# A change to a kernel

A Trainium2 kernel in Tile. Each change is traced through the code before it is run; then its result is given, and at the end why.

## The inputs

From the reference program:

~~~python
D_MODEL = 1024
BATCH = 1
SEQ = 256
DEPTH = 1
CHUNK = 64
GLA_HEADS = 4
GLA_DK = 64
GLA_DV = 128
GLA_GATE_RANK = 16
GLA_TAU = 16.0
ATT_HEADS = 8
ATT_DH = 64
IDX_HEADS = 8
IDX_DH = 32
TOPK_MAX = 256
Q_BLOCK = CHUNK
REL_BUCKETS = 32
REL_MAX_DIST = 128
N_GROUPS = 4
EXPERTS_PER_GROUP = 8
N_EXPERTS = N_GROUPS * EXPERTS_PER_GROUP
EXPERT_TOPK = 2
D_EXPERT = 128
EPS = 1e-6
GLA_QK_W = GLA_HEADS * GLA_DK
GLA_V_W = GLA_HEADS * GLA_DV
ATT_W = ATT_HEADS * ATT_DH
IDX_Q_W = IDX_HEADS * IDX_DH
SPLITS = (GLA_QK_W, GLA_QK_W, GLA_V_W, GLA_V_W, GLA_GATE_RANK, ATT_W, ATT_W, ATT_W, IDX_Q_W, IDX_DH, IDX_HEADS, D_MODEL, D_MODEL)
D_IN = 2 * GLA_QK_W + 2 * GLA_V_W + GLA_GATE_RANK + 3 * ATT_W + IDX_Q_W + IDX_DH + IDX_HEADS + 2 * D_MODEL
DEPTH_2 = 2
N_A_LAYERS = DEPTH_2 // 2
N_B_LAYERS = DEPTH_2 - N_A_LAYERS
D_FF = 2816
D_RNN = 1344
N_LRU_BLOCKS = 16
LRU_BLOCK = D_RNN // N_LRU_BLOCKS
CONV_WIDTH = 4
LRU_C = 8.0
N_HEADS = 16
HEAD_DIM = 64
Q_BLOCK_2 = 128
def setup_inputs(seed=0):
    out = dict(first_inputs(seed))
    for name, value in second_inputs(seed + 1).items():
        if name != "x":
            out[name + "_2"] = value
    return out
def setup_inputs(seed=0):
    import zlib
    import numpy as np
    out = dict(_drawn_inputs(seed))
    spreads = {}
    factors = {'g_gla': 4.161,
     'g_q': 8.0,
     'g_k': 8.0,
     'b_re': 8.0,
     'rg_b_a_2': 21.656,
     'rg_b_x_2': 8.0,
     'rel_bias': 3.267,
     'b_rg': 6.391,
     'ffn1_post_g_2': 2.727,
     'ffn2_post_g_2': 3.395,
     'kv_norm_g_2': 2.914}
    for name, (base, spread) in spreads.items():
        noise = np.random.default_rng([zlib.crc32(name.encode()), seed]).standard_normal(out[name].shape)
        drawn = base * np.exp(spread * noise) if base else spread * noise
        out[name] = jnp.asarray(drawn.astype(out[name].dtype))
    for name, factor in factors.items():
        out[name] = (out[name] * factor).astype(out[name].dtype)
    return out
~~~

## The kernel

This version passes the check below. Parts that the changes do not touch are left out, as marked.

~~~python
import math
from contextlib import ExitStack
import numpy as np
import concourse.bass as bass
import concourse.tile as tile
from concourse import mybir
F32 = mybir.dt.float32
FR = mybir.dt.float32r
I32 = mybir.dt.int32
ALU = mybir.AluOpType
AF = mybir.ActivationFunctionType
AX = mybir.AxisListType
PSUM = bass.MemoryType.PSUM
D = 1024
T = 256
FF = 2816
NJ = FF // 256
RNN = 1344
RT = 11
RP = RT * 128
BLK = 84
FA = (2, 2)
TAIL = {('ffn1', 0): 4, ('ffn2', 0): 4, ('ffn1', 1): 3, ('ffn2', 1): 4}
EPS = 1e-6
NEG = -1.0e30
FILL = -3.0e38
MARK = -3.3e38
PAIRS = [(m, k) for m in range(RT) for k in range(RT)
# ... lines 29 to 31 left out
SP = np.cumsum([0, 256, 256, 512, 512, 16, 512, 512, 512, 256, 32, 8, 1024, 1024])
(QA, KA, VA, RA, ALR, QB, KB, VB, QI, KI, WI, GA, GB) = [int(v) for v in SP[:-1]]
def _cols(w, c0, n=256):
    return w.reshape(8, 128, -1)[:, :, c0:c0 + n].transpose(1, 0, 2).reshape(128, -1)
def _rows(w, r0, nk):
    return w[r0:r0 + 128 * nk].reshape(nk, 128, -1).transpose(1, 0, 2).reshape(128, -1)
def _rows4(w, c0):
    return w.reshape(4, 128, 1024)[:, :, c0:c0 + 512].transpose(1, 0, 2).reshape(128, -1)
def _bucket():
    rel = np.arange(-255, 257)
    n = np.abs(rel)
    nf = np.maximum(n, 1).astype(np.float32)
    large = 8 + (np.log(nf / np.float32(8)) / np.float32(math.log(16)) * np.float32(8)).astype(np.int32)
    large = np.minimum(large, 15)
    return np.where(rel > 0, 16, 0) + np.where(n < 8, n, large)
def constants():
# ... lines 48 to 61 left out
    ]
    cst = np.ascontiguousarray(np.concatenate([np.asarray(a, np.float32) for a in parts], 1))
    oh = np.ascontiguousarray((np.arange(32)[:, None] == _bucket()[None, :]).astype(np.float32))
    return cst, oh, np.eye(128, dtype=np.float32)
C_ID, C_LT, C_TS, C_TI, C_CI, C_CA, C_AD, C_IO, C_ON, C_W4, C_W8, C_GO = (
    0, 128, 256, 384, 512, 514, 642, 770, 1282, 1410, 1414, 1422)
BG = ['g_mix', 'g_ffn', 'kv_norm_g_2'] + [f'{n}{l}' for l in range(2) for n in (
    'ffn1_pre_g_2', 'ffn1_post_g_2', 'mix_pre_g_2', 'mix_post_g_2', 'ffn2_pre_g_2', 'ffn2_post_g_2')]
def pack(i):
    i = {k: np.asarray(v) for k, v in i.items()}
    w = i['w_in'][0]
    z = lambda *s: np.zeros(s, np.float32)
    ch = []
    for j in range(2):
# ... lines 76 to 79 left out
    ch.append(_cols(misc, 0))
    for c0, n in ((KA, 1), (VA, 2), (QA, 1), (RA, 2), (QB, 2), (KB, 2)):
        for j in range(n):
            ch.append(_cols(w, c0 + 256 * j))
    for nm, c0 in (('w_br_gla', GA), ('w_br_att', GB)):
# ... lines 85 to 95 left out
    def ffn(n, l):
        g, u, d = (i[f'{n}_w_{s}_2'][l] for s in ('gate', 'up', 'down'))
        for j in range(NJ):
            ch.append(_cols(g, 256 * j))
            ch.append(_cols(u, 256 * j))
            if 2 <= j < NJ + 2 - TAIL[n, l]:
                ch.append(_rows(d, 256 * (j - 2), 2))
        for j in range(NJ - TAIL[n, l], NJ):
            ch.append(_rows(d, 256 * j, 2))
# ... lines 105 to 140 left out
    cst, oh, idn = constants()
    def rt(v):
        v = v.reshape(-1, RNN)
        v = np.concatenate([v, z(v.shape[0], RP - RNN)], 1)
        return v.reshape(-1, RT, 128).transpose(2, 0, 1).reshape(128, -1)
    par = np.concatenate([rt(i['rg_conv_w_2'][0]), rt(i['rg_conv_b_2'][0]), rt(i['rg_b_a_2'][0]),
                          rt(i['rg_b_x_2'][0]), rt(i['rg_lambda_2'][0])], 1)
    bg = np.stack([i[n].reshape(-1) if n in i else i[n[:-1]][int(n[-1])] for n in BG])
    bs = np.concatenate([i['b_rg'][0], i['b_re'][0], i['b_fgate_2']])[None]
    out = {
# ... lines 151 to 153 left out
        'gc': np.stack([i['g_gla'][0], np.tile(i['g_q'][0], 2), np.tile(i['g_k'][0], 2)], 1),
# ... lines 155 to 161 left out
def build(tc, A, out, dbg=None, stop=None, lookback=(5, 8, 8)):
    nc = tc.nc
    dbg = dbg or (lambda name, ap: None)
    with ExitStack() as ctx:
        _build(tc, nc, A, out, dbg, stop, lookback, ctx)
def _build(tc, nc, A, out, dbg, stop, wbufs, ctx):
    E = ctx.enter_context
    V, S, G, PE = nc.vector, nc.scalar, nc.gpsimd, nc.tensor
    cp = E(tc.tile_pool(name="cp", bufs=1))
    mm = E(tc.tile_pool(name="mm", bufs=2, space=PSUM))
    wr = E(tc.tile_pool(name="wr", bufs=wbufs[0]))
    wh = E(tc.tile_pool(name="wh", bufs=wbufs[1]))
    wl = E(tc.tile_pool(name="wl", bufs=wbufs[2]))
    sm = E(tc.tile_pool(name="sm", bufs=4))
    tp = E(tc.tile_pool(name="tp", bufs=3))
    gp = E(tc.tile_pool(name="gp", bufs=2))
    xp = E(tc.tile_pool(name="xp", bufs=1))
    dr = E(tc.tile_pool(name="dr", bufs=1, space=bass.MemoryType.DRAM))
    def pm(tag="A"):
        return mm.tile([128, 512], F32, name="ps" + tag)
    def wide(tag):
        return [pm(tag), pm(tag)]
    def half(tag="half"):
        return tp.tile([128, 512], F32, name=tag, bufs={"half": 3, "hA": 4, "hC": 4}[tag])
    def accs2():
        return [[pm("C"), pm("C")], [pm("D"), pm("D")]]
    def bcast_rows(ap, n):
        return bass.AP(tensor=ap.tensor, offset=ap.offset, ap=[[0, 128], [1, n]])
    ci = [0]
    class Chunk:
        def __init__(self, nk, eng="AVAV", pool=None):
# ... lines 193 to 196 left out
            for q in range(2):
                hi = (pool or wh).tile([128, 1024], FR, name="hi")
                lo = (pool or wl).tile([128, 1024], FR, name="lo")
                rq = wr.tile([128, 1024], F32, name="raw")
# ... lines 201 to 205 left out
                (V if eng[2 * q + 1] == "V" else G).tensor_tensor(lo, rq, hi.bitcast(F32), op=ALU.subtract)
                self.t.append(tuple(z.rearrange("p (k n) -> p k n", k=self.per) for z in (hi, lo)))
        def at(self, k, c0, n):
            return tuple(z[:, k % self.per, c0:c0 + n] for z in self.t[k // self.per])
    class Plain:
        def __init__(self, hi, lo):
            self.t = (hi, lo)
        def at(self, k, c0, n):
            return tuple(z[:, k, c0:c0 + n] for z in self.t)
    def split(hi, lo, src):
        S.copy(hi, src)
        V.tensor_tensor(lo, src, hi.bitcast(F32), op=ALU.subtract)
    def mm3(o, a, b, first, last):
        PE.matmul(o, a[0], b[0], start=first, stop=False)
        PE.matmul(o, a[0], b[1], start=False, stop=False)
        PE.matmul(o, a[1], b[0], start=False, stop=last)
    def mmf(o, a, b, first=True, last=True):
        PE.matmul(o, a, b, start=first, stop=last)
    def turn(o, a, eye):
        if eye is idt:
            PE.transpose(o, a, idt)
        else:
            mmf(o, a, eye)
    def ix(w, *s):
        return tuple(q[s] for q in w)
    h = cp.tile([128, 2, D], F32, name="h")
    xr = A['x'].rearrange("(a p) d -> p a d", p=128)
    idt = cp.tile([128, 128], F32, name="idt")
    nc.sync.dma_start(h[:, 0], xr[:, 0])
    cst = cp.tile([128, A['cst'].shape[1]], F32, name="cst")
    mhalf = cp.tile([128, 8], F32, name="mhalf")
    V.memset(mhalf, -0.5)
    S.activation(sm.tile([128, 8], F32, name="m8"), mhalf, AF.Square)
    flip = cst[:, C_ID:C_ID + 128]
    ones = cst[:, C_ON:C_ON + 128]
    def gain(name):
        t = gp.tile([128, D], F32, name="g")
        nc.sync.dma_start(t, bcast_rows(A['bg'][BG.index(name):BG.index(name) + 1], D))
        return t
    def rsq(y, v, n):
        G.tensor_tensor(y, v, mhalf[:, 0:n], op=ALU.pow)
    def rstd(parts, mul=1.0, meanwhile=lambda j: None):
        ss = sm.tile([128, 2], F32, name="ss")
        v = sm.tile([128, 1], F32, name="v")
        y = sm.tile([128, 1], F32, name="y")
        for j, p_ in enumerate(parts):
            junk = tp.tile([128, 512], F32, name="junk", bufs=1)
# ... lines 253 to 260 left out
    def transpose_split(src, dst, tt, k0, ptag="B"):
        p = pm(ptag)
        p4 = p.rearrange("p (k t) -> p k t", k=4)
        for k in range(4):
            PE.transpose(p4[:, k], src[:, k * 128:k * 128 + 128], idt)
        s = (slice(None), slice(k0, k0 + 4), slice(tt * 128, tt * 128 + 128))
        split(dst[0][s], dst[1][s], p4)
    def hnorm(tt):
        return rstd([h[:, tt, 0:512], h[:, tt, 512:1024]])
    def pre_a(tt, gb, r=None):
        parts = []
        for hf in range(2):
            s = slice(hf * 512, hf * 512 + 512)
            o = half()
            V.tensor_tensor(o, h[:, tt, s], gb[:, s], op=ALU.mult)
            parts.append(o)
        r = r or hnorm(tt)
        V.tensor_scalar(parts[0], parts[0], r, None, op0=ALU.mult)
        S.activation(parts[1], parts[1], AF.Copy, scale=r)
        return parts, r
    def pre_b(tt, parts, dst, ptag="B"):
        for hf in range(2):
            transpose_split(parts[hf], dst, tt, hf * 4, ptag)
    def pre(tt, gb, dst):
        pre_b(tt, pre_a(tt, gb)[0], dst)
    def newx(n="x"):
        return xp.tile([128, 8, T], FR, name=n + "h"), xp.tile([128, 8, T], FR, name=n + "l")
    def ws(o, W, c0, x, nk=8):
        for k in range(nk):
            mm3(o, W.at(k, c0, 128), ix(x, slice(None), k), k == 0, k == nk - 1)
    def ts(o, x, tt, W, c0, n, nk=8):
        for k0 in range(0, nk, 4):
            for a, b in ((0, 0), (0, 1), (1, 0)):
                for k in range(k0, k0 + 4):
                    mmf(o, x[a][:, k, tt * 128:tt * 128 + 128], W.at(k, c0, n)[b], a + b + k == 0,
                        a == 1 and k == nk - 1)
    def kchunk(eng="AVAV"):
        return Chunk(8, eng)
    def attend_a(qT_, kT_, g4, qt, bias, op, add=None):
        nk = 128 * (qt + 1)
        ps = [pm("A").rearrange("p (a k) -> p a k", a=2) for _ in range(2)]
        for a in range(2):
            for pq in range(2):
                r0 = 64 * pq
                mmf(ps[pq][:, a, 0:nk], qT_[r0:r0 + 64, g4 * 2 + a, qt * 128:qt * 128 + 128],
                    kT_[r0:r0 + 64, g4 * 2 + a, 0:nk])
        out = []
        for pq in range(2):
            lg = half(("hA", "hC")[pq]).rearrange("p (a k) -> p a k", a=2)[:, :, 0:nk]
            mx = sm.tile([128, 2], F32, name="mx2")
            sr = sm.tile([128, 2], F32, name="sr2")
            for a in range(2):
                V.tensor_tensor_reduce(out=lg[:, a], in0=ps[pq][:, a, 0:nk], in1=bias(pq, a), scale=1.0, scalar=FILL,
                                       op0=op, op1=ALU.max, accum_out=mx[:, a:a + 1])
            if add is None:
                V.tensor_scalar(mx, mx, -1.0, None, op0=ALU.mult)
            else:
                V.tensor_tensor(mx, mx, add(pq), op=ALU.add)
                V.scalar_tensor_tensor(mx, mx, -1.0, add(pq), op0=ALU.mult, op1=ALU.add)
            for a in range(2):
                S.activation(lg[:, a], lg[:, a], AF.Exp, bias=mx[:, a:a + 1], accum_out=sr[:, a:a + 1])
            V.reciprocal(sr, sr)
            for a in range(2):
# ... lines 324 to 326 left out
    def attend_b(lgs, v, g4, qt, out_split, eye, tag="C"):
        nk = 128 * (qt + 1)
        po_ = pm(tag)
        PT = []
        for pq in range(2):
            p = pm("B")
            for kt in range(qt + 1):
                for j in range(2):
                    turn(p[:, (kt * 2 + j) * 128:(kt * 2 + j) * 128 + 128], lgs[pq][:, j, kt * 128:kt * 128 + 128], eye)
            t = half(("hA", "hC")[pq])
            S.copy(t[:, 0:2 * nk], p[:, 0:2 * nk])
            PT.append(t)
        for a in range(2):
            for kt in range(qt + 1):
                for pq in range(2):
                    hh = g4 * 4 + 2 * a + pq
                    r0 = 64 * pq
                    mmf(po_[r0:r0 + 64, a * 128:a * 128 + 128], v[:, kt, hh * 64:hh * 64 + 64],
                        PT[pq][:, (kt * 2 + a) * 128:(kt * 2 + a) * 128 + 128], kt == 0, kt == qt)
        s = (slice(None), slice(g4 * 2, g4 * 2 + 2), slice(qt * 128, qt * 128 + 128))
        split(out_split[0][s], out_split[1][s], po_[:, 0:256].rearrange("p (a q) -> p a q", a=2))
    par = cp.tile([128, A['par'].shape[1]], F32, name="par")
    bs = cp.tile([128, 52], F32, name="bs")
    wrt = cp.tile([128, 8, 36], F32, name="wrt")
    wfh = cp.tile([128, 8, 16], FR, name="wfh")
    wfl = cp.tile([128, 8, 16], FR, name="wfl")
    gb = gain('g_mix')
    nc.sync.dma_start(idt, A['idn'])
    X = newx()
    pre(0, gb, X)
    def late_params():
        nc.scalar.dma_start(wrt.rearrange("p k n -> p (k n)"), A['wr'])
        nc.scalar.dma_start(par, A['par'])
        t = half()[:, 0:128]
        nc.scalar.dma_start(t, A['wf'])
        split(wfh, wfl, t.rearrange("p (k n) -> p k n", k=8))
    with ExitStack() as fctx:
        FE = fctx.enter_context
        fb = FE(tc.tile_pool(name="fb", bufs=1))
        ft = FE(tc.tile_pool(name="ft", bufs=2))
        sb_ = FE(tc.tile_pool(name="sb", bufs=1))
        prod = sb_.tile([128, 8, T], F32, name="prod")
        vb = gp.tile([128, D], F32, name="g").rearrange("p (a n) -> p a n", a=2)
        lctx = ExitStack()
        lb = lctx.enter_context(tc.tile_pool(name="lb", bufs=1))
        todo, side = [], []
        def fill(n=1, m=0):
            for _ in range(n):
                if todo:
                    todo.pop(0)()
                for _ in range(m):
                    if side:
                        side.pop(0)()
        def add_ts(nj, tag, done):
            W, ps = [], []
            for tt in range(2):
                for j in range(nj):
                    def f(tt=tt, j=j):
                        if tt == 0:
                            W.append(kchunk("AVAP"))
                        if j == 0 and (nj == 2 or tt == 0):
                            ps.append(pm(tag))
                        c0 = (j if nj == 2 else tt) * 256
                        ts(ps[-1][:, c0:c0 + 256], X, tt, W[j], 0, 256)
                        if j == nj - 1:
                            done(tt, ps[-1])
                    todo.append(f)
        def add_ws(tag, done):
            st = []
            for m in range(2):
                def f(m=m):
                    if m == 0:
                        st.extend((kchunk(), pm(tag)))
                    ws(st[1][:, m * T:m * T + T], st[0], m * 128, X)
                    if m == 1:
                        done(st[1])
                todo.append(f)
        add_ts(2, "D", lambda tt, p: S.copy(vb[:, tt], p))
        gc = fb.tile([128, 3], F32, name="gc")
        rel = fb.tile([32, 8], F32, name="rel")
        ohb = half("hA")[0:32]
        wal = lb.tile([32, 256], F32, name="wal")
        fill()
        nc.sync.dma_start(h[:, 1], xr[:, 1])
        fill()
        for t, u in ((cst, A['cst']), (bs, bcast_rows(A['bs'], 52)), (gc, A['gc']), (rel, A['rel']), (ohb, A['oh']),
                     (wal, A['wal'])):
            nc.sync.dma_start(t, u)
        late = [todo.pop(0), todo.pop(0)]
        pre(1, gb, X)
        qi = fb.tile([128, 2, T], F32, name="qi")
        add_ws("A", lambda p: S.copy(qi.rearrange("p m t -> p (m t)"), p))
        fill(2)
        kiT = fb.tile([128, T], F32, name="kiT")
        aw = fb.tile([64, T], F32, name="aw")
        V.memset(aw[0:32], 1.0)
        def misc(p):
            S.copy(kiT, p[:, 0:T])
            S.copy(aw[0:16], p[0:16, T:2 * T])
            S.activation(aw[32:64], p[32:64, T:2 * T], AF.Copy, scale=1.0 / 16.0)
        add_ws("A", misc)
        fill(2)
        V.tensor_scalar(gc[:, 1:2], gc[:, 1:2], 0.125, None, op0=ALU.mult)
        todo.extend(late)
        ka = lb.tile([128, 512], F32, name="ka")
        kaps = []
        add_ts(1, "A", lambda tt, p: kaps.append(p))
        va = gp.tile([128, D], F32, name="g").rearrange("p (a n) -> p a n", a=2)
        add_ts(2, "D", lambda tt, p: S.copy(va[:, tt], p))
        qaT = fb.tile([128, 2, T], F32, name="qaT")
        add_ws("D", lambda p: S.activation(qaT.rearrange("p a t -> p (a t)"), p, AF.Copy, scale=0.125))
        sr = []
        def swish(tt, p):
            th = half("hC")
            S.activation(th, p, AF.Tanh, scale=0.5)
            V.scalar_tensor_tensor(th, th, 1.0, p, op0=ALU.add, op1=ALU.mult)
            sr.append(th)
        add_ts(2, "D", swish)
        nrm = {}
        def normed(nm):
            def f(tt, p):
                sq = half("hA")
                S.activation(sq, p, AF.Square)
                s8 = sm.tile([128, 8], F32, name="s8")
                y8 = sm.tile([128, 8], F32, name="y8")
                V.tensor_reduce(s8, sq.rearrange("p (a d) -> p a d", a=8), axis=AX.X, op=ALU.add)
                V.tensor_scalar(s8, s8, 1.0 / 64, EPS, op0=ALU.mult, op1=ALU.add)
                rsq(y8, s8, 8)
                qf = half("hA")
                V.tensor_tensor(qf.rearrange("p (a d) -> p a d", a=8), p.rearrange("p (a d) -> p a d", a=8),
                                y8.rearrange("p (a o) -> p a o", o=1).to_broadcast([128, 8, 64]), op=ALU.mult)
                nrm[nm, tt] = qf
            return f
        add_ts(2, "A", normed("q"))
        add_ts(2, "A", normed("k"))
        def add_gates(get):
            for j in range(4):
                add_ws("D", lambda p, j=j: S.activation(
                    get()[:, 2 * j:2 * j + 2].rearrange("p a t -> p (a t)"), p, AF.Tanh, scale=0.5))
        def add_branch(src, done):
            WB = []
            for j in range(2):
                for m2 in range(2):
                    def f(j=j, m2=m2):
                        if m2 == 0:
                            WB.append(Chunk(4))
                        p = pm("D")
                        for m in range(2):
                            ws(p[:, m * T:m * T + T], WB[j], (m2 * 2 + m) * 128, src, nk=4)
                        done(slice(j * 4 + m2 * 2, j * 4 + m2 * 2 + 2), p)
                    todo.append(f)
        def flat(t, s):
            return t[:, s].rearrange("p a t -> p (a t)")
        yT = (fb.tile([128, 4, T], FR, name="yh"), fb.tile([128, 4, T], FR, name="yl"))
        add_gates(lambda: prod)
        add_branch(yT, lambda s, p: V.scalar_tensor_tensor(flat(prod, s), flat(prod, s), 1.0, p, op0=ALU.add,
                                                           op1=ALU.mult))
        pz = pm("C")
        for tt in range(2):
            mmf(pz[:, tt * 256:tt * 256 + 256], aw[0:32, tt * 128:tt * 128 + 128], wal)
        e = half("hC")
        ls = half("hC")
        S.activation(e, pz, AF.Abs)
        S.activation(e, e, AF.Exp, scale=-1.0)
        S.activation(e, e, AF.Ln, bias=ones[:, 0:1])
        V.scalar_tensor_tensor(ls, pz, 0.0, e, op0=ALU.min, op1=ALU.subtract)
        fill()
        wiT = []
        for tt in range(2):
            p = pm("B")
            PE.transpose(p[:, 0:32], aw[32:64, tt * 128:tt * 128 + 128], idt[32:64, 32:64])
            w_ = fb.tile([128, 8], F32, name=f"wi{tt}")
            V.tensor_copy(w_, p[:, 0:8])
            wiT.append(w_)
        d1 = dr.tile([8, 512], F32, name="d1")
        p = pm("B")
        mmf(p[0:8], rel, ohb)
        bv = half("hA")[0:8]
        S.copy(bv, p[0:8])
        nc.gpsimd.dma_start(d1, bv)
        mb, mneg = [], []
        for qt in range(2):
            nk = 128 * (qt + 1)
            sc = ft.tile([128, 256], F32, name="q", bufs=4)[:, 0:nk]
            for hp in range(4):
                p = pm("AB"[hp % 2]).rearrange("p (a k) -> p a k", a=2)
                for a in range(2):
                    hh = hp + 4 * a
                    r0 = 32 * hp
                    mmf(p[:, a, 0:nk], qi[r0:r0 + 32, hh // 4, qt * 128:qt * 128 + 128], kiT[r0:r0 + 32, 0:nk])
                rl = half("hA").rearrange("p (a k) -> p a k", a=2)
                S.activation(rl[:, :, 0:nk], p[:, :, 0:nk], AF.Relu)
                for a in range(2):
                    hh = hp + 4 * a
                    if hh == 0:
                        V.tensor_scalar(sc, rl[:, a, 0:nk], wiT[qt][:, 0:1], None, op0=ALU.mult)
                    else:
                        V.scalar_tensor_tensor(sc, rl[:, a, 0:nk], wiT[qt][:, hh:hh + 1], sc, op0=ALU.mult, op1=ALU.add)
                if hp % 2:
                    fill()
            V.tensor_tensor(sc[:, nk - 128:nk], sc[:, nk - 128:nk], cst[:, C_AD:C_AD + 128], op=ALU.add)
            dbg(f'sc{qt}', sc)
            m_ = ft.tile([128, 256], F32, name="q", bufs=4)[:, 0:nk]
            def top(sc=sc):
                m8 = sm.tile([128, 8], F32, name="m8")
                V.max(out=m8, in_=sc)
                V.match_replace(out=sc, in_to_replace=m8, in_values=sc, imm_value=MARK)
            side.extend([top] * 8)
            side.append(lambda sc=sc, m_=m_: V.tensor_scalar(m_, sc, -3.2e38, NEG, op0=ALU.is_gt, op1=ALU.mult))
            mneg.append(m_)
        dec = lb.tile([128, 2, 4], F32, name="dec")
        ps, pd = pm("C"), pm("B")
        for tt in range(2):
            mmf(ps[:, tt * 256:tt * 256 + 256], cst[:, C_LT:C_LT + 128], ls[:, tt * 256:tt * 256 + 256])
            for hp in range(2):
                mmf(pd[:, hp * 4 + tt * 2:hp * 4 + tt * 2 + 2], ls[:, tt * 256 + hp * 128:tt * 256 + hp * 128 + 128],
                    cst[:, C_CI:C_CI + 2])
        e2 = half("hC")
        S.activation(e2, ps, AF.Exp, scale=1.0 / 16)
        S.activation(dec.rearrange("p a c -> p (a c)"), pd[:, 0:8], AF.Exp, scale=1.0 / 16)
        V.tensor_tensor(ka, kaps[0], e2, op=ALU.mult)
        fill(4, 2)
        St = []
        for c2 in range(2):
            p = pm("A")
            for c in range(2 * c2, 2 * c2 + 2):
                r0 = 64 * (c % 2)
                q = p[:, (c % 2) * 256:(c % 2) * 256 + 256]
                for hh in range(4):
                    mmf(q[64 * (hh % 2):64 * (hh % 2) + 64, (hh // 2) * 128:(hh // 2) * 128 + 128],
                        ka[r0:r0 + 64, c2 * 256 + hh * 64:c2 * 256 + hh * 64 + 64],
                        va[r0:r0 + 64, c2, hh * 128:hh * 128 + 128])
                St.append(lb.tile([128, 2, 128], F32, name="St", bufs=4))
                for hp in range(2):
                    if c == 0:
                        V.tensor_copy(St[c][:, hp], q[:, hp * 128:hp * 128 + 128])
                    else:
                        V.scalar_tensor_tensor(St[c][:, hp], St[c - 1][:, hp], dec[:, hp, c:c + 1],
                                               q[:, hp * 128:hp * 128 + 128], op0=ALU.mult, op1=ALU.add)
        fill(6, 2)
        pe = [pm("C"), pm("C")]
        for c in range(4):
            for pq in range(2):
                for a in range(2):
                    mmf(pe[pq][64 * (c % 2):64 * (c % 2) + 64, (c // 2) * 256 + a * 128:(c // 2) * 256 + a * 128 + 128],
                        qaT[64 * pq:64 * pq + 64, a, c * 64:c * 64 + 64], St[c][64 * pq:64 * pq + 64, a])
        of = []
        for pq in range(2):
            s4 = sm.tile([128, 4], F32, name="s4")
            y4 = sm.tile([128, 4], F32, name="y4")
            sq = half("hC")
            S.activation(sq, pe[pq], AF.Square)
            V.tensor_reduce(s4, sq.rearrange("p (a d) -> p a d", a=4), axis=AX.X, op=ALU.add)
# ... lines 580 to 587 left out
            of.append(sq)
        fill(2, 2)
        for tt in range(2):
            p = pm("C")
# ... lines 592 to 595 left out
            s = (slice(None), slice(0, 4), slice(tt * 128, tt * 128 + 128))
            S.activation(yT[0][s], p4, AF.Copy, scale=gc[:, 0:1])
            V.scalar_tensor_tensor(yT[1][s], p4, gc[:, 0:1], yT[0][s].bitcast(F32), op0=ALU.mult, op1=ALU.subtract)
        lctx.close()
        gbt = FE(tc.tile_pool(name="sg", bufs=1)).tile([128, 8, T], F32, name="gbt")
        add_gates(lambda: gbt)
        while side:
            side.pop(0)()
        for qt in range(2):
            nk = 128 * (qt + 1)
            p = pm("B")
            mmf(p[:, 0:nk], flip, mneg[qt])
            m_ = fb.tile([128, nk], F32, name=f"mb{qt}")
            S.copy(m_, p[:, 0:nk])
            mb.append(m_)
        qT, kT = [fb.tile([128, 4, T], F32, name=nm + "T") for nm in "qk"]
        def spin(nm, tt):
            qf = nrm[nm, tt]
            p2 = pm("B")
            for k in range(4):
                turn(p2[:, k * 128:k * 128 + 128], qf[:, k * 128:k * 128 + 128], flip if nm == "q" else idt)
            S.activation((qT if nm == "q" else kT)[:, :, tt * 128:tt * 128 + 128], p2.rearrange("p (k t) -> p k t", k=4),
                         AF.Copy, scale=gc[:, 1:2] if nm == "q" else gc[:, 2:3])
        atT = (fb.tile([128, 4, T], FR, name="ath"), fb.tile([128, 4, T], FR, name="atl"))
        order = ((0, 0), (0, 1), (1, 0), (1, 1))
        lgs = {}
        def biases(qt, g4):
            nk = 128 * (qt + 1)
            bts = []
            for pq in range(2):
                bt = ft.tile([128, 2, 256], F32, name="bt")[:, :, 0:nk]
                nc.gpsimd.dma_start(bt, bass.AP(tensor=d1.tensor, offset=d1.offset + 128 - 128 * qt + 512 * (g4 * 4 + pq),
                                                ap=[[1, 128], [1024, 2], [1, nk]]))
                G.tensor_tensor(bt, bt, mb[qt].rearrange("p (o k) -> p o k", o=1).to_broadcast([128, 2, nk]),
                                op=ALU.add)
                bts.append(bt)
            return bts
        def at_a(i):
            bts = biases(*order[i])
            lgs[i] = attend_a(qT, kT, order[i][1], order[i][0], lambda pq, a: bts[pq][:, a], ALU.add)
        def at_b(i):
            attend_b(lgs[i], vb, order[i][1], order[i][0], atT, flip)
# ... lines 638 to 650 left out
        def mixed(s, p):
            t, x0, x1 = flat(gbt, s), flat(mx[0], s), flat(mx[1], s)
            V.scalar_tensor_tensor(t, t, 1.0, p, op0=ALU.add, op1=ALU.mult)
            V.tensor_tensor(t, t, flat(prod, s), op=ALU.add)
            S.activation(x0, t, AF.Copy, scale=0.5)
            V.scalar_tensor_tensor(x1, t, 0.5, x0.bitcast(F32), op0=ALU.mult, op1=ALU.subtract)
# ... lines 657 to 660 left out
    bh = cp.tile([128, 22], F32, name="bh")
    nsp = cp.tile([128, 2, 11], F32, name="nsp")
    with ExitStack() as mctx:
        ME = mctx.enter_context
        mp = ME(tc.tile_pool(name="mp", bufs=1))
        mt = ME(tc.tile_pool(name="mt", bufs=2))
        gb = gain('g_ffn')
        xs = (mp.tile([128, 2, D], FR, name="xsh"), mp.tile([128, 2, D], FR, name="xsl"))
        oh = mp.tile([128, 2, 4], F32, name="oh")
        wi = mp.tile([128, 2, 8], F32, name="wi")
        po = accs2()
        WO = [Chunk(2) for _ in range(4)]
        def w_out(tt, k0, k1):
            for nh in range(2):
                for k in range(k0, k1):
                    mm3(po[tt][nh], ix(mx, slice(None), k, slice(tt * 128, tt * 128 + 128)),
                        WO[k // 2].at(k % 2, nh * 512, 512), k == 0, k == 7)
                if k1 == 8:
                    s = slice(nh * 512, nh * 512 + 512)
                    V.tensor_tensor(h[:, tt, s], po[tt][nh], h[:, tt, s], op=ALU.add)
        def first_max(v, n, w0, o, mval):
            q = mt.tile([128, 8], F32, name="fq")
            qm = sm.tile([128, 1], F32, name="fm")
            V.tensor_reduce(mval, v, axis=AX.X, op=ALU.max)
            V.scalar_tensor_tensor(q[:, 0:n], v, mval, cst[:, w0:w0 + n], op0=ALU.is_equal, op1=ALU.mult)
            V.tensor_reduce(qm, q[:, 0:n], axis=AX.X, op=ALU.max)
            V.tensor_scalar(o, q[:, 0:n], qm, None, op0=ALU.is_equal)
        def col(nm):
            return sm.tile([128, 1], F32, name=nm)
        def route(tt):
# ... lines 691 to 707 left out
            L = mt.tile([128, 36], F32, name="L")
# ... lines 709 to 717 left out
        def weigh(tt, L, gm):
# ... lines 719 to 721 left out
            ex = mt.tile([128, 4], F32, name="ex")
            S.activation(ex, L[:, 0:4], AF.Exp, bias=ng, accum_out=gs)
            el = mt.tile([128, 8], F32, name="el")
# ... lines 725 to 727 left out
            o1 = mt.tile([128, 8], F32, name="o1")
            o2 = mt.tile([128, 8], F32, name="o2")
# ... lines 730 to 743 left out
        r0 = route(0)
# ... lines 745 to 747 left out
        for tt in range(2):
            dbg(f'h1_{tt}', h[:, tt])
        dbg('oh', oh)
        rk = mp.tile([128, 2], F32, name="rk")
        for tt in range(2):
# ... lines 753 to 757 left out
            t4 = mt.tile([128, 4], F32, name="t4")
            V.tensor_tensor(t4, p[:, 0:4], oh[:, tt], op=ALU.mult)
            V.tensor_reduce(rk[:, tt:tt + 1], t4, axis=AX.X, op=ALU.add)
        def choose(g0, first_slot):
            r_ = rk
            if first_slot:
                r_ = mt.tile([128, 2], F32, name="rk2")
                V.tensor_scalar(r_, rk, -float(first_slot), None, op0=ALU.add)
            sel = mt.tile([128, 2, 256], FR, name="sel")
            for tt in range(2):
                V.tensor_scalar(sel[:, tt], cst[:, C_IO + g0 * 128:C_IO + g0 * 128 + 256], r_[:, tt:tt + 1], None,
                                op0=ALU.is_equal)
            return sel, [tuple(mt.tile([128, 8, 128], FR, name=n, bufs=3) for n in ("xgh", "xgl")) for _ in range(2)]
        def gather(sel, xg, part):
            p = pm("B")
            for k in range(2):
                for tt in range(2):
                    for q in range(2):
                        k0 = (part * 2 + k) * 128
                        mmf(p[:, k * 256:k * 256 + 256], xs[q][:, tt, k0:k0 + 128], sel[:, tt], tt + q == 0, tt + q == 2)
            s = slice(part * 2, part * 2 + 2)
            for g in range(2):
                split(xg[g][0][:, s], xg[g][1][:, s], p.rearrange("p (k g s) -> p g k s", k=2, g=2)[:, g])
        def weights_of(sel, g):
            cb = mt.tile([128, 8], F32, name="cb")
            p = pm("B")
            for tt in range(2):
                mmf(p[:, 0:8], sel[:, tt, g * 128:g * 128 + 128].bitcast(F32), wi[:, tt], tt == 0, tt == 1)
            V.tensor_copy(cb, p[:, 0:8])
            return cb
        def slots_of(sel, g):
            sT = mt.tile([128, 2, 128], FR, name="sT")
            p = pm("B")
            for tt in range(2):
                PE.transpose(p[:, tt * 128:tt * 128 + 128], sel[:, tt, g * 128:g * 128 + 128].bitcast(F32), idt)
            S.copy(sT, p[:, 0:256].rearrange("p (a t) -> p a t", a=2))
            return sT
        def gate(p, cb, e):
            t = mt.tile([128, 128], F32, name="sgm")
            S.activation(t, p[:, 0:128], AF.Silu)
            V.scalar_tensor_tensor(t, t, cb[:, e:e + 1], p[:, 128:256], op0=ALU.mult, op1=ALU.mult)
            return t
        def turned_split(t):
            p = pm("B")
            PE.transpose(p[:, 0:128], t, idt)
            hd = (mt.tile([128, 128], FR, name="hdh"), mt.tile([128, 128], FR, name="hdl"))
            split(hd[0], hd[1], p[:, 0:128])
            return hd
        def halves(ya):
            yg = [tuple(half(n).bitcast(FR) for n in ("hA", "hC")) for _ in range(2)]
            for nh in range(2):
                split(*yg[nh], ya[nh])
            return yg
        def scatter(yg, sT, tt, nh):
            s = slice(nh * 512, nh * 512 + 512)
            p = pm("B")
            for q in range(2):
                mmf(p, sT[:, tt], yg[nh][q], q == 0, q == 1)
            V.tensor_tensor(h[:, tt, s], p, h[:, tt, s], op=ALU.add)
# ... lines 817 to 821 left out
        for tt in range(2):
            mmf(p[:, 0:4], ones, oh[:, tt], tt == 0, tt == 1)
        nmax = mp.tile([128, 1], F32, name="nmax")
        nint = mp.tile([128, 1], I32, name="nint")
# ... lines 826 to 829 left out
        e = mp.tile([128, 11], F32, name="le")
        s_ = mp.tile([128, 11], F32, name="ls")
        s2 = mp.tile([128, 11], F32, name="ls2")
        po = mp.tile([128, 11], F32, name="lpo")
        S.activation(e, lam, AF.Abs)
        S.activation(e, e, AF.Exp, scale=-1.0)
        V.tensor_scalar(s_, e, 2.0, None, op0=ALU.add)
        V.reciprocal(s_, s_)
        V.tensor_tensor(s_, s_, e, op=ALU.mult)
        V.tensor_tensor(s2, s_, s_, op=ALU.mult)
# ... lines 840 to 843 left out
        V.scalar_tensor_tensor(po, s_, 2.0, po, op0=ALU.mult, op1=ALU.mult)
        V.tensor_scalar(e, lam, -1.0, 0.0, op0=ALU.mult, op1=ALU.max)
        V.tensor_tensor(po, po, e, op=ALU.add)
        V.tensor_scalar(nsp[:, 0], po, -4.0, None, op0=ALU.mult)
        V.tensor_scalar(nsp[:, 1], po, 2.0, None, op0=ALU.mult)
        c0 = ci[0]
        later = {}
        prev = None
        DW = None
        def finish(ya, e, hd, DW):
            for nh in range(2):
                mm3(ya[nh], hd, DW.at(e % 2, nh * 512, 512), e == 0, e == 7)
        for g in range(4):
# ... lines 857 to 861 left out
            for e in range(8):
                GU = Chunk(8, "AVAP")
                if e % 2 == 0:
                    DW = Chunk(2, "AVAP")
# ... lines 866 to 883 left out
                def put(i, ya=ya, sT=sT, yg=[]):
                    if not yg:
                        yg.extend(halves(ya))
                    scatter(yg, sT, i // 2, i % 2)
# ... lines 888 to 893 left out
        def quarter_chunk(c, q):
            raw = half()
            nc.sync.dma_start(raw, A['ws'][c][:, q * 512:q * 512 + 512])
            w = tuple(half(n).bitcast(FR) for n in ("hA", "hC"))
            split(*w, raw)
            return w
# ... lines 900 to 923 left out
    for tt in range(2):
# ... lines 925 to 927 left out
    def postnorm(accs, tt, gq, scaled):
        t = []
        def gained(hf):
            t.append(half())
            V.tensor_tensor(t[hf], accs[hf], gq[:, hf * 512:hf * 512 + 512], op=ALU.mult)
        r = rstd(accs, 4.0 if scaled else 1.0, gained)
        for hf in range(2):
            s = slice(hf * 512, hf * 512 + 512)
            V.scalar_tensor_tensor(h[:, tt, s], t[hf], r, h[:, tt, s], op0=ALU.mult, op1=ALU.add)
    pend = []
    def flush():
        while pend:
            pend.pop()()
    def begin(gb, X, one, two, r=(None, None)):
        p0, r0 = pre_a(0, gb, r[0])
        pre_b(0, p0, X)
        flush()
        one()
        p1, r1 = pre_a(1, gb, r[1])
        two()
        pre_b(1, p1, X)
        return r0, r1
    def ts_a(Ws, X, tt, scale=1.0, tag="A"):
        p = pm(tag)
        for q in range(2):
            ts(p[:, q * 256:q * 256 + 256], X, tt, Ws[q], 0, 256)
        t = half("hA")
        S.activation(t, p, AF.Copy, scale=scale)
        return t
    def ts_b(t, tt, dst):
        p = pm("B")
        for k in range(4):
            PE.transpose(p[:, k * 128:k * 128 + 128], t[:, k * 128:k * 128 + 128], idt)
        dst(tt, p)
    def turned(gb, X, put, eng="AVAV", scale=1.0):
        Ws = [[], []]
        t = {}
        def a(c, tt, tag="A"):
            if not Ws[c]:
                Ws[c].extend([kchunk(eng), kchunk(eng)])
            t[c, tt] = ts_a(Ws[c], X, tt, scale, tag)
        def b(c, tt):
            ts_b(t[c, tt], tt, lambda tt, p: put(c, tt, p))
        begin(gb, X, lambda: a(0, 0), lambda: a(1, 0))
        b(0, 0)
        return a, b
    def down_pair(accs, tt, hid, DW, first, last):
        for f, nh in (((0, 0), (1, 0), (0, 1), (1, 1)) if last else ((0, 0), (0, 1), (1, 0), (1, 1))):
            mm3(accs[tt][nh], ix(hid, slice(None), f, slice(tt * 128, tt * 128 + 128)),
                DW.at(f, nh * 512, 512), first and f == 0, last and f == 1)
    def ffn(n, l, r=(None, None), nd=4):
        with ExitStack() as c2:
            hp = c2.enter_context(tc.tile_pool(name="hp", bufs=2))
            wd = c2.enter_context(tc.tile_pool(name="wd", bufs=nd or 1))
            gb, gq = gain(f'{n}_pre_g_2{l}'), gain(f'{n}_post_g_2{l}')
            X = newx()
# ... lines 984 to 987 left out
            def dn(j, tts=(0, 1)):
                if dw[j] is None:
                    dw[j] = Chunk(2, pool=wd if nd and j < NJ - 2 else None)
                for tt in tts:
                    down_pair(accs, tt, hid[j], dw[j], j == 0, j == NJ - 1)
            def newhid(j):
                hid[j] = (hp.tile([128, 2, T], FR, name="hh", bufs=4), hp.tile([128, 2, T], FR, name="hl", bufs=4))
            def gu_a(j, tt):
                if gu[j] is None:
                    gu[j] = (kchunk(), kchunk())
                    newhid(j)
                p = pm()
                for q in range(2):
                    ts(p[:, q * 256:q * 256 + 256], X, tt, gu[j][q], 0, 256)
                t = hp.tile([128, 256], F32, name="hs")
                S.activation(t, p[:, 0:256], AF.Silu)
                V.tensor_tensor(t, t, p[:, 256:512], op=ALU.mult)
                hs[j, tt] = t
            def gu_b(j, tt):
                p = pm("B")
                for f in range(2):
                    PE.transpose(p[:, f * 128:f * 128 + 128], hs[j, tt][:, f * 128:f * 128 + 128], idt)
                s = (slice(None), slice(None), slice(tt * 128, tt * 128 + 128))
                split(hid[j][0][s], hid[j][1][s], p[:, 0:256].rearrange("p (f t) -> p f t", f=2))
            def gu_ws(j):
# ... lines 1013 to 1022 left out
                t = hp.tile([128, 512], F32, name="hs")
# ... lines 1024 to 1044 left out
        nj = (nt + 1) // 2
        Ws = [None] * nj
        def part(j, tt):
            if Ws[j] is None:
                Ws[j] = Chunk(2)
            for f in range(2):
                k = 2 * j + f
                if k >= nt:
                    continue
                for nh in range(2):
                    mm3(accs[tt][nh], xT(k, slice(tt * 128, tt * 128 + 128)),
                        Ws[j].at(f, nh * 512, 512), k == 0, k == nt - 1)
# ... lines 1057 to 1059 left out
        for tt in range(2):
# ... lines 1061 to 1064 left out
    def lru(l):
        with ExitStack() as c2:
# ... lines 1067 to 1069 left out
            X = newx()
            lt = c2.enter_context(tc.tile_pool(name="lt", bufs=50))
            def tile_(dt=F32):
                return lt.tile([128, T], dt, name="t")
            rec, rs, ge, aa, th, sq = ([None] * RT for _ in range(6))
            cur = [None, -1]
            def intile(i):
                if cur[1] != i // 2:
                    cur[0], cur[1] = kchunk("AVAP" if i < RT else "VVVP"), i // 2
                return cur[0], (i % 2) * 128
            raw = [tile_() for _ in range(8)]
            def put(c, tt, p):
                for f in range(4):
                    (S.copy if f % 2 else V.tensor_copy)(raw[4 * c + f][:, tt * 128:tt * 128 + 128],
                                                         p[:, f * 128:f * 128 + 128])
# ... lines 1085 to 1107 left out
            def gate_in(m):
                j = (m + 1) // 2
                if m % 2 or m == 0:
                    banks[j] = pm("CDCDAB"[j])
                W, c0 = intile(RT + m)
                ws(banks[j][:, (m + 1) % 2 * T:(m + 1) % 2 * T + T], W, c0, X)
# ... lines 1114 to 1138 left out
            def after(a, b):
                tc.add_manual_dep(b.ins, a.ins.name,
                                  mybir.DependencyInfo(mybir.DependencyClass.NoSync, mybir.DependencyReason.DATA),
                                  reason="one activation table at a time")
# ... lines 1143 to 1176 left out
    with ExitStack() as actx:
        kp = actx.enter_context(tc.tile_pool(name="kp", bufs=1))
        K_ = kp.tile([128, 8, T], F32, name="K")
        Vv = kp.tile([128, 2, D], F32, name="Vv")
        bf = kp.tile([16, 1], F32, name="bf")
        nc.scalar.dma_start(bf, bass.AP(tensor=A['bs'].tensor, offset=A['bs'].offset + 36, ap=[[1, 16], [1, 1]]))
        cq = kp.tile([128, 2, 16], F32, name="cq")
        cT = kp.tile([16, T], F32, name="cT")
        d3 = dr.tile([16, T], F32, name="d3")
        xk = ExitStack()
        xkp = xk.enter_context(tc.tile_pool(name="xk", bufs=1))
        gb = gain('kv_norm_g_2')
        X = (xkp.tile([128, 8, T], FR, name="kxh"), xkp.tile([128, 8, T], FR, name="kxl"))
        def vproj(c, tt):
            if not Ws[c]:
                Ws[c].extend([kchunk(), kchunk()])
            p = pm("AB"[c])
            for q in range(2):
                ts(p[:, q * 256:q * 256 + 256], X, tt, Ws[c][q], 0, 256)
            S.copy(Vv[:, tt, c * 512:c * 512 + 512], p)
# ... lines 1197 to 1199 left out
        for r_ in rk_:
            t = kp.tile([128, 1], F32, name=f"rkv{len(rkv)}")
# ... lines 1202 to 1209 left out
        z = kp.tile([16, T], F32, name="fz")
        e = kp.tile([16, T], F32, name="fe")
        S.activation(e, p, AF.Abs, bias=bf)
        S.activation(e, e, AF.Exp, scale=-1.0)
        S.activation(e, e, AF.Ln, bias=ones[0:16, 0:1])
        V.tensor_scalar(z, p, bf, 0.0, op0=ALU.add, op1=ALU.min)
        V.tensor_tensor(e, z, e, op=ALU.subtract)
        V.memset(z, 1.0)
        V.tensor_tensor_scan(cT, z, e, 0.0, op0=ALU.mult, op1=ALU.add)
        nc.gpsimd.dma_start(d3, cT)
        p = pm()
        for tt in range(2):
            PE.transpose(p[:, tt * 16:tt * 16 + 16], cT[:, tt * 128:tt * 128 + 128], idt[0:16, 0:16])
        V.tensor_copy(cq.rearrange("p a b -> p (a b)"), p[:, 0:32])
        for j in range(4):
            W = kchunk()
# ... lines 1226 to 1231 left out
        with ExitStack() as c2:
            ap_ = c2.enter_context(tc.tile_pool(name="ap", bufs=1))
            at = c2.enter_context(tc.tile_pool(name="at", bufs=2))
            gb, gq = gain('mix_pre_g_21'), gain('mix_post_g_21')
            X = newx()
            qT = ap_.tile([128, 8, T], F32, name="aq")
            def put(c, tt, p):
                S.copy(qT[:, 4 * c:4 * c + 4, tt * 128:tt * 128 + 128], p.rearrange("p (k t) -> p k t", k=4))
            ta, tb = turned(gb, X, put, scale=0.125)
            tb(1, 0)
            oT = (ap_.tile([128, 8, T], FR, name="oh"), ap_.tile([128, 8, T], FR, name="ol"))
            cm = cst[:, C_CA:C_CA + 128].rearrange("p (o k) -> p o k", o=1).to_broadcast([128, 4, 128])
            accs = accs2()
            WO = [None] * 4
            def heads(hg, qt):
                nk = 128 * (qt + 1)
                ck = at.tile([128, 4, nk], F32, name=f"ck{qt}")
                nc.gpsimd.dma_start(ck, bass.AP(tensor=d3.tensor, offset=d3.offset + hg * 4 * T,
                                                ap=[[0, 128], [T, 4], [1, nk]]))
                G.tensor_tensor(ck[:, :, nk - 128:nk], ck[:, :, nk - 128:nk], cm, op=ALU.add)
                def c_of(pq):
                    return cq[:, qt, hg * 4 + pq:hg * 4 + 4:2]
                lgs = attend_a(qT, K_, hg, qt, lambda pq, a: ck[:, a * 2 + pq], ALU.subtract, c_of)
                return lgs, Vv, hg, qt, oT, idt, "D"
            def w_o(j, tt):
                if WO[j] is None:
                    WO[j] = Chunk(2)
                for f in range(2):
                    k = 2 * j + f
                    for nh in range(2):
                        mm3(accs[tt][nh], ix(oT, slice(None), k, slice(tt * 128, tt * 128 + 128)),
                            WO[j].at(f, nh * 512, 512), k == 0, k == 7)
# ... lines 1264 to 1285 left out
    for tt in range(2):
        nc.sync.dma_start(orr[:, tt], h[:, tt])
def kernel(**inputs):
    import concourse.bacc as bacc
    from concourse.bass_utils import run_bass_kernel_spmd
    arrays = {f"in_{k}_dram": v for k, v in pack(inputs).items()}
    nc = bacc.Bacc("TRN2", target_bir_lowering=False, num_devices=1)
    A = {k[3:-5]: nc.dram_tensor(k, v.shape, mybir.dt.from_np(v.dtype), kind="ExternalInput").ap()
         for k, v in arrays.items()}
    out = nc.dram_tensor("out_0_dram", (T, D), F32, kind="ExternalOutput").ap()
    with tile.TileContext(nc) as tc:
        build(tc, A, out)
    r = run_bass_kernel_spmd(nc, [arrays], core_ids=[0])
    return r.results[0]["out_0_dram"].reshape(1, T, D)
~~~

## The check

Each version is built for the chip and then run in the instruction-level simulator with its race detector on. The run must end, and the outputs must be finite and agree with the reference within bounds. A version can fail by a data race, a semaphore race, a deadlock, NaN or inf, wrong values, a read of memory that it has not written, or a refusal by the build. The simulator fills memory that was never written with NaN and refuses most reads of bytes that still belong to an earlier tile. Tile gives a tile its slot at its first write; tiles of one tag take their slots in the order in which the code first writes them, while other ready work may be reordered; a deadlock over slots is found when the kernel is built.

## Change 1, to the kernel above

~~~diff
--- before.py
+++ after.py
@@ -20,6 +20,7 @@
 RP = RT * 128
 BLK = 84
 FA = (2, 2)
+FB = (2, 0, 1, 3)
 TAIL = {('ffn1', 0): 4, ('ffn2', 0): 4, ('ffn1', 1): 3, ('ffn2', 1): 4}
 EPS = 1e-6
 NEG = -1.0e30
@@ -355,10 +356,10 @@
     X = newx()
     pre(0, gb, X)
     def late_params():
-        nc.scalar.dma_start(wrt.rearrange("p k n -> p (k n)"), A['wr'])
-        nc.scalar.dma_start(par, A['par'])
+        nc.sync.dma_start(wrt.rearrange("p k n -> p (k n)"), A['wr'])
+        nc.sync.dma_start(par, A['par'])
         t = half()[:, 0:128]
-        nc.scalar.dma_start(t, A['wf'])
+        nc.sync.dma_start(t, A['wf'])
         split(wfh, wfl, t.rearrange("p (k n) -> p k n", k=8))
     with ExitStack() as fctx:
         FE = fctx.enter_context
@@ -377,13 +378,13 @@
                 for _ in range(m):
                     if side:
                         side.pop(0)()
-        def add_ts(nj, tag, done):
+        def add_ts(nj, tag, done, eng="AVAP"):
             W, ps = [], []
             for tt in range(2):
                 for j in range(nj):
                     def f(tt=tt, j=j):
                         if tt == 0:
-                            W.append(kchunk("AVAP"))
+                            W.append(kchunk(eng))
                         if j == 0 and (nj == 2 or tt == 0):
                             ps.append(pm(tag))
                         c0 = (j if nj == 2 else tt) * 256
@@ -401,7 +402,7 @@
                     if m == 1:
                         done(st[1])
                 todo.append(f)
-        add_ts(2, "D", lambda tt, p: S.copy(vb[:, tt], p))
+        add_ts(2, "D", lambda tt, p: S.copy(vb[:, tt], p), "AVAV")
         gc = fb.tile([128, 3], F32, name="gc")
         rel = fb.tile([32, 8], F32, name="rel")
         ohb = half("hA")[0:32]
@@ -504,6 +505,18 @@
         bv = half("hA")[0:8]
         S.copy(bv, p[0:8])
         nc.gpsimd.dma_start(d1, bv)
+        fill(FB[0])
+        dec = lb.tile([128, 2, 4], F32, name="dec")
+        ps, pd = pm("C"), pm("B")
+        for tt in range(2):
+            mmf(ps[:, tt * 256:tt * 256 + 256], cst[:, C_LT:C_LT + 128], ls[:, tt * 256:tt * 256 + 256])
+            for hp in range(2):
+                mmf(pd[:, hp * 4 + tt * 2:hp * 4 + tt * 2 + 2], ls[:, tt * 256 + hp * 128:tt * 256 + hp * 128 + 128],
+                    cst[:, C_CI:C_CI + 2])
+        e2 = half("hC")
+        S.activation(e2, ps, AF.Exp, scale=1.0 / 16)
+        S.activation(dec.rearrange("p a c -> p (a c)"), pd[:, 0:8], AF.Exp, scale=1.0 / 16)
+        V.tensor_tensor(ka, kaps[0], e2, op=ALU.mult)
         mb, mneg = [], []
         for qt in range(2):
             nk = 128 * (qt + 1)
@@ -522,8 +535,7 @@
                         V.tensor_scalar(sc, rl[:, a, 0:nk], wiT[qt][:, 0:1], None, op0=ALU.mult)
                     else:
                         V.scalar_tensor_tensor(sc, rl[:, a, 0:nk], wiT[qt][:, hh:hh + 1], sc, op0=ALU.mult, op1=ALU.add)
-                if hp % 2:
-                    fill()
+                fill(FB[1 + hp % 2])
             V.tensor_tensor(sc[:, nk - 128:nk], sc[:, nk - 128:nk], cst[:, C_AD:C_AD + 128], op=ALU.add)
             dbg(f'sc{qt}', sc)
             m_ = ft.tile([128, 256], F32, name="q", bufs=4)[:, 0:nk]
@@ -534,18 +546,7 @@
             side.extend([top] * 8)
             side.append(lambda sc=sc, m_=m_: V.tensor_scalar(m_, sc, -3.2e38, NEG, op0=ALU.is_gt, op1=ALU.mult))
             mneg.append(m_)
-        dec = lb.tile([128, 2, 4], F32, name="dec")
-        ps, pd = pm("C"), pm("B")
-        for tt in range(2):
-            mmf(ps[:, tt * 256:tt * 256 + 256], cst[:, C_LT:C_LT + 128], ls[:, tt * 256:tt * 256 + 256])
-            for hp in range(2):
-                mmf(pd[:, hp * 4 + tt * 2:hp * 4 + tt * 2 + 2], ls[:, tt * 256 + hp * 128:tt * 256 + hp * 128 + 128],
-                    cst[:, C_CI:C_CI + 2])
-        e2 = half("hC")
-        S.activation(e2, ps, AF.Exp, scale=1.0 / 16)
-        S.activation(dec.rearrange("p a c -> p (a c)"), pd[:, 0:8], AF.Exp, scale=1.0 / 16)
-        V.tensor_tensor(ka, kaps[0], e2, op=ALU.mult)
-        fill(4, 2)
+        fill(FB[3], 2)
         St = []
         for c2 in range(2):
             p = pm("A")
~~~

### Trace

1. The diff, in order.
   - A new constant `FB = (2, 0, 1, 3)`.
   - `late_params`: three loads (`wrt`, `par`, and `t` of tag `half`) move from the scalar queue to the sync queue.
   - `add_ts` gains `eng="AVAP"`, passed to `kchunk`. The `vb` projection passes `"AVAV"`, so its `lo` subtractions can change engine.
   - After `nc.gpsimd.dma_start(d1, bv)`: `fill(FB[0])`, then the moved block with `dec`, `ps` (PSUM tag C), `pd` (tag B), `e2` (tag hC) and the multiply into `ka`.
   - In the score loop, `if hp % 2: fill()` becomes `fill(FB[1 + hp % 2])`.
   - After the loop the old block is gone, and `fill(4, 2)` becomes `fill(FB[3], 2)`.

2. `late_params`. Do the three loads keep their consumers ordered? The destinations and tiles are unchanged, and `split(wfh, wfl, t...)` reads `t` after its load in traced code, so Tile places the wait on the DMA's completion. By the DMA page of the Trainium skill, two DMAs on one queue are not ordered by the queue. These three write different tiles (`wrt`, `par`, `t`), so no such order is needed. The call to `late_params` is on no printed line. Nothing here fails.

3. The `eng` argument. The printed line is `(V if eng[2 * q + 1] == "V" else G).tensor_tensor(lo, rq, hi.bitcast(F32), op=ALU.subtract)`. For `"AVAV"`, q=1 reads character 3, which is V, so the second `lo` goes to VectorE instead of GpSimd. The operands are `wr`, `wh` and `wl` tiles, which are in SBUF and legal for VectorE. The two characters at even positions are unchanged. Closed.

4. The chunk order. `todo` is a FIFO (`todo.pop(0)()`), and each weight chunk is made inside a queued item. No item changes place in the queue; only the places where items are popped change. The order in which chunks are taken from `ws` therefore stays that of `pack`. The remaining question is whether each non-queued statement comes after the items it needs.

5. The queue, counted.
   - The `vb` call appends 4 items. Two single `fill()` calls pop the tt=0 pair, and `late = [todo.pop(0), todo.pop(0)]` takes the tt=1 pair.
   - The `qi` items (2) and the `misc` items (2) are each emptied by a `fill(2)`.
   - `todo.extend(late)` then adds 2 items. After them come ka (2, from `add_ts(1, "A", ...)`), va (4), qaT (2), swish (4), q (4), k (4), gates (8) and branch (4): 34 in all.
   - Call them 1 to 34. Items 1-2 are late, 3 is ka at tt=0, 4 is ka at tt=1, 5-8 are va, and 9-10 are qaT.

6. What items 3 and 4 do. With nj=1, item 3 has tt=0: it makes the chunk, runs `ps.append(pm(tag))`, and calls `ts(ps[-1][:, c0:c0 + 256], X, tt, W[j], 0, 256)` with `c0 = (j if nj == 2 else tt) * 256` = 0. It then calls `done`, which appends the tile to `kaps`. Item 4 has tt=1 and c0=256. It makes no new tile, writes columns 256 to 511 of the same bank, and appends the same tile again. `kaps[0]` therefore exists after item 3, while its upper half is written only by item 4.

7. Pops in the old order. The `fill()` after `ls` runs item 1. The score loop fills at hp=1 and hp=3 of both qt, running items 2, 3, 4 and 5. The multiply `V.tensor_tensor(ka, kaps[0], e2, op=ALU.mult)` follows item 5, so both halves are written.

8. Pops in the new order. The `fill()` after `ls` runs item 1. `fill(FB[0])` is `fill(2)` and runs items 2 and 3. The moved block comes next, and its multiply is issued with item 4 still in the queue. Does it read only the first half? `ka` is `[128, 512]`, `e2` is a `half("hC")` of 512 columns, and `kaps[0]` is the whole `[128, 512]` PSUM tile from `pm("A")`, with no slice. Columns 256 to 511, the second 1 KiB of the 2 KiB bank, have no writer yet under this tile.

9. Could anything else fill or order those columns? Item 4 is next popped by `fill(FB[1 + hp % 2])`. At qt=0, hp=0 that is `fill(0)`; at hp=1 it is `fill(1)`, which runs item 4. That trace point is after the multiply, so Tile records a write after a read: item 4 waits for the multiply, and the multiply does not wait for item 4. The first matmul of item 3 carries `start=True`, but the PSUM page of the Trainium skill says that clears status bits over the bank and leaves the data.

10. What lies there. Tag A has two slots. On the printed lines `qi` takes the first, `misc` the second, and the ka tile follows in a reused slot. Both earlier tiles wrote 512 columns through `ws`, so the upper half still holds an earlier tile's bytes, which the simulator refuses to have read. Had the bank been clean, it would hold NaN. Either way the read itself is the fault, before any value reaches `St`.

11. The rest of the moved block. `ls` is written by `V.scalar_tensor_tensor(ls, pz, ...)` before it. `cst` is loaded earlier on sync. `pd` columns 0 to 7 are written by hp·4 + tt·2 of width 2: 0, 2, 4 and 6, so all 8. `ps` takes both 256-column halves. These reads are covered.

12. Slots. Does the early block tie up tags? Tag hC gets `e`, `ls` and `e2` in the same order as before, with the swish tiles after them. In the score loop, tag A at hp=0 has the slot not held by the ka tile, and its reader `S.activation(rl...)` frees it before hp=2. No cycle shows.

13. The later counts. Pops before `St` are 1+2+4+3 = 10, so va (items 5-8) and qaT (9-10) are done before `St` and `pe`. Side pops before `St` fall from 8 to 6, and `fill(6, 2)` drains the remainder before `mneg` is used. These places hold.

14. Weighing. One fault was found: the unsliced read of `kaps[0]` after item 3 but before item 4. It is fixed by trace order, so every schedule meets it, and no build rule on operands stands before it. The forecast is a refused read of PSUM columns 256 to 511 that this tile has not written, at the `ka` multiply.

Verdict before the run: it reads memory that it has not written, or goes out of bounds (chance of passing: 3 in 100).

### Result

The version read memory that it had not written, or went out of bounds.

~~~text
RuntimeError: Attempt to read data for psum tensor psA_482 (id: 13) accessed memory that's potentially conflicting with
  - psA_274 (line 182, 
~~~

## Trying a fix

Steps 8 to 10 found this fault. `psA_482` is the ka tile; `psA_274`, to which line 182 (before the cut) belongs, likely the slot's earlier tile. One repair is to pop item 4 before the multiply: `FB[0]` = 3, and `FB[3]` = 2 keeps ten pops before `St`.

~~~diff
--- before.py
+++ after.py
@@ -21,5 +21,5 @@
 BLK = 84
 FA = (2, 2)
-FB = (2, 0, 1, 3)
+FB = (3, 0, 1, 2)
 TAIL = {('ffn1', 0): 4, ('ffn2', 0): 4, ('ffn1', 1): 3, ('ffn2', 1): 4}
 EPS = 1e-6
~~~

Items 2, 3 and 4 now run before the moved block, so both halves of `kaps[0]` are written when the multiply reads it. The score loop pops 5 to 8 and the last fill 9 and 10, which completes va and qaT before their readers. Side pops before `St` fall to 4, and the later fills drain the rest. Item 4 makes no new tile or chunk, so slots gain little risk; a fault in the sync loads or another hidden one is the remaining danger. Chance of passing: 91 in 100.

The patched version passed the check.

The run confirms that popping item 4 before the multiply is enough for the check; the patched version was not run on a chip. The patch cures the fault. It gives up item 4 after the moved block and one item of the fill after the score loop. A multiply split into two 256-column halves, the second after item 4, should also do, but it was not run. `FB[3]` = 2 was not tested alone and is not proven necessary.

## Why change 1 failed

The rule is the one in the check: most reads, this one among them, may touch only bytes that the tile itself has written, and an unsliced operand reads the whole tile. Tile orders accesses as they are traced, so it cannot make the multiply wait for a write that is traced after it. Before the change, the score loop's four `fill()` calls protected these lines by running item 4 first.

A chip would be harmed (not run): the Trainium skill's PSUM page says that `first_mm` clears bits, not data, so `ka` for the second 128 tokens would be formed from stale PSUM data.

The trace in hindsight. The forecast was right. Step 8 decided it, by counting three pops before the unsliced read of `kaps[0]`; step 9 followed item 4 to its pop at hp=1. The result settles the alternative in step 10: the slot held an earlier tile's bytes, not NaN. Step 13's ten pops before `St` hold in the patched version too, with four side pops there instead of six. Step 2 notes that the call to `late_params` is unprinted; the failing run shows nothing about that step, and the patched version passed with the sync loads in place.

To carry over. When a block is moved across pops of a work queue, count the items popped before each read in it, and check that every queued item that writes bytes the read touches has already run.
